# A change to a kernel

A Trainium2 kernel in raw Bass. Each change is traced through the code before it is run; then its result is given, and at the end why.

## The inputs

From the reference program:

~~~python
D_MODEL = 1024
BATCH = 1
SEQ = 256
DEPTH = 2
MEM_LEN = 256
EPS = 1e-6
GLA_HEADS = 4
GLA_DV = 96
GLA_DK = 48
GLA_QK = GLA_HEADS * GLA_DK
GLA_WIDTH = GLA_HEADS * GLA_DV
GLA_GATE_RANK = 16
GLA_TAU = 16.0
GLA_CHUNK = 64
CONV_WIDTH = 256
CONV_K = 3
MLA_HEADS = 6
MLA_NOPE = 64
MLA_ROPE = 32
MLA_V = 64
MLA_Q_RANK = 256
MLA_KV_RANK = 256
MLA_WIDTH = MLA_HEADS * MLA_V
ROPE_BASE = 10000.0
Q_BLOCK = 128
D_MIX = GLA_WIDTH + CONV_WIDTH + MLA_WIDTH
MEM_HEADS = 4
MEM_HEAD_DIM = 128
MEM_INNER = MEM_HEADS * MEM_HEAD_DIM
IN_SPLITS = (GLA_QK, GLA_QK, GLA_WIDTH, GLA_GATE_RANK, GLA_WIDTH,
             CONV_WIDTH, CONV_WIDTH, CONV_WIDTH, CONV_WIDTH,
             MLA_Q_RANK, MLA_KV_RANK, MLA_ROPE, MLA_WIDTH)
IN_WIDTH = sum(IN_SPLITS)
N_A_LAYERS = DEPTH // 2
N_B_LAYERS = DEPTH - N_A_LAYERS
D_FF = 2816
RMS_EPS = 1e-6
S5_GROUP_CH = 16
S5_GROUPS = D_MODEL // S5_GROUP_CH
S5_STATE = 64
DT_MIN = 0.001
DT_MAX = 0.1
N_HEADS = 16
HEAD_DIM = D_MODEL // N_HEADS
def setup_inputs(seed=0):
    out = dict(first_inputs(seed))
    for name, value in second_inputs(seed + 1).items():
        if name != "x":
            out[name + "_2"] = value
    return out
def setup_inputs(seed=0):
    import zlib
    import numpy as np
    out = dict(_drawn_inputs(seed))
    spreads = {}
    factors = {'gla_b_gate': 8.0,
     'gla_norm': 4.701,
     'mla_q_norm': 8.0,
     'mla_kv_norm': 8.0,
     'norm_xattn': 8.0,
     'norm_mem': 8.0,
     'ffn1_norm_2': 4.89,
     'mix_norm_2': 6.037,
     'ffn2_norm_2': 5.372,
     's5_a_re_2': 64.0,
     's5_a_im_2': 2.713,
     's5_log_dt_2': 2.806,
     's5_b_re_2': 3.773,
     's5_b_im_2': 3.841,
     's5_c_re_2': 3.835,
     's5_c_im_2': 3.807,
     'kv_norm_2': 8.0,
     'k_norm_cmp_2': 31.417,
     'k_norm_slc_2': 8.0,
     'k_norm_win_2': 8.0,
     'cmp_pos_k_2': 8.0,
     'q_norm_2': 8.0,
     'cmp_pos_v_2': 8.0}
    for name, (base, spread) in spreads.items():
        noise = np.random.default_rng([zlib.crc32(name.encode()), seed]).standard_normal(out[name].shape)
        drawn = base * np.exp(spread * noise) if base else spread * noise
        out[name] = __import__('jax').numpy.asarray(drawn.astype(out[name].dtype))
    for name, factor in factors.items():
        out[name] = (out[name] * factor).astype(out[name].dtype)
    return out
~~~

## The kernel

This version passes the check below. Parts that the changes do not touch are left out, as marked.

~~~python
import math
from contextlib import ExitStack
import numpy as np
import concourse.bass as bass
from concourse import mybir
F32 = mybir.dt.float32
F32R = mybir.dt.float32r
I32 = mybir.dt.int32
U8 = mybir.dt.uint8
ALU = mybir.AluOpType
ACT = mybir.ActivationFunctionType
AX = mybir.AxisListType
P = 128
SEQ, D, DEPTH = 256, 1024, 2
T = SEQ // P
KT = D // P
# ... lines 17 to 37 left out
FC = 256
NFC = D_FF // FC
GROUPS, STATE, GCH = 64, 64, 16
NJ = GROUPS // 2
NH, HD, NKV = 16, 64, 4
# ... lines 43 to 46 left out
ARENA = 25792
# ... lines 48 to 52 left out
RING = 6
# ... lines 54 to 65 left out
def bc(ap, axis, n):
    a = [list(x) for x in ap.ap]
    a.insert(axis, [0, n])
    return bass.AP(tensor=ap.tensor, offset=ap.offset, ap=a)
class Book:
# ... lines 71 to 76 left out
    def done(self, sem, *labels, frees=()):
        n = self.count[sem] = self.count.get(sem, 0) + 1
        for x in labels:
            assert x not in self.seen, x
            self.seen[x] = (sem, n)
        for bank in frees:
            self.new_frees.setdefault(bank, []).append((sem, n))
        return self.sems[sem], 1
    def when(self, label):
        if not self.final:
            return self.sems["weights_used"], 1
        sem, n = self.values[label]
        return self.sems[sem], n
# ... lines 90 to 94 left out
def build(nc, book, d, out, bias_rows):
    ctx = ExitStack()
    done, when = book.done, book.when
    with ctx:
# ... lines 99 to 108 left out
        f_silu = sb("f_silu", [P, T, FC])
        f_hid = sb("f_hid", [P, T, FC])
        gain = sb("gain", [P, P])
        ident = sb("ident", [P, P])
# ... lines 113 to 118 left out
        arena = sb("arena", [P, ARENA])
        psum = ctx.enter_context(nc.psum_tensor("psum", [P, 8, 512], F32))
# ... lines 121 to 198 left out
        def two_heads(v):
            return v.rearrange("p (a k) -> p a k", a=2)
# ... lines 201 to 209 left out
        for e in ("pe", "act", "dve", "pool"):
            for s in ("setup", "lift", "norm", "acc", "gla", "conv", "mla", "softmax", "mem", "s5", "nsa", "cmp"):
                sem(f"{s}_{e}")
# ... lines 213 to 229 left out
        def split(name, w, width=512):
# ... lines 231 to 264 left out
        def hi_parts(act, end):
            for u in range(conv_next["act"], min(end, N_UNITS)):
                s = u % RING
                act.wait_ge(w_landed[s], 32 * (u // RING + 1))
                if u >= RING:
                    act.wait_ge(used, u - RING + 1)
                nc.scalar.activation(w_hi[:, s, 0:size(u)], w_raw[:, s, 0:size(u)], ACT.Copy).then_inc(hi_ready, 1)
            conv_next["act"] = max(end, conv_next["act"])
        def lo_parts(dve, end):
            for u in range(conv_next["dve"], min(end, N_UNITS)):
                s = u % RING
                dve.wait_ge(hi_ready, u + 1)
                nc.vector.tensor_tensor(w_lo[:, s, 0:size(u)], w_raw[:, s, 0:size(u)],
                                        w_hi[:, s, 0:size(u)].bitcast(F32), ALU.subtract).then_inc(lo_ready, 1)
            conv_next["dve"] = max(end, conv_next["dve"])
# ... lines 280 to 282 left out
        def take(pe, pool, name):
            b = pools[pool][turn[pool] % len(pools[pool])]
            turn[pool] += 1
            free_bank(pe, b, name)
            return b
        def free_bank(pe, b, name):
            if b in holder and book.final:
                assert holder[b] in book.frees, holder[b]
                for s, n in book.frees[holder[b]]:
                    pe.wait_ge(sems[s], n)
            holder[b] = name
# ... lines 294 to 299 stand in the diff
            k, kts = x_first, sum(units[u][1] for u in range(first, first + n_units))
            for u in range(first, first + n_units):
                s = u % RING
# ... lines 303 to 327 left out
        def chunk_end(name):
            return chunks[name][0] + chunks[name][1]
        def pe_lift(pe, tag, src, n, ready, pairs=None, pool=None):
            for f in range(n // 2) if pairs is None else pairs:
# ... lines 332 to 338 left out
                last.then_inc(*done("lift_pe", f"{tag}.turned{f}"))
        def act_lift(act, tag, n, g, first=0, pairs=None):
            for f in range(n // 2) if pairs is None else pairs:
                act.wait_ge(*when(f"{tag}.turned{f}"))
# ... lines 343 to 366 left out
        def act_squares(act, tag, src, i, width, ready, junk_free):
            for x in ([] if callable(ready) else list(ready)) + list(junk_free):
                act.wait_ge(*when(x))
            for t in range(T):
                if callable(ready):
                    act.wait_ge(*when(ready(t)))
# ... lines 373 to 376 left out
        def dve_mean(dve, tag, i, n, width, ready):
            dve.wait_ge(*when(ready))
# ... lines 379 to 394 left out
        def act_root_table(act, tag, after):
            for x in after:
                act.wait_ge(*when(x))
            nc.scalar.activation(ssq[:, 119:120], ident[:, 0:1], ACT.Sqrt).then_inc(*done("norm_act", f"{tag}.table"))
        def act_norm(act, tag, i, ready, junk_free=()):
# ... lines 400 to 404 left out
        def dve_residual(dve, tag, names, before={}):
# ... lines 406 to 427 left out
        def pe_turn(pe, tag, j, job):
# ... lines 429 to 435 left out
            last.then_inc(*done("softmax_pe", f"{tag}.turned{j}"))
        def act_exp(act, tag, j, job):
            for i in range(2):
                act.wait_ge(*when(f"{tag}.max{j}"))
                if j >= len(job["slots"]):
                    act.wait_ge(*when(f"{tag}.turned{j - len(job['slots'])}"))
                nk = job["nk"]
                src = slot(j, job, 0)[:, i, 0:nk] if job["bias"] is not None else bank(f"{tag}.s{j}")[:, i * SEQ:i * SEQ + nk]
# ... lines 444 to 483 left out
        def pool_attend(pool, tag, jobs):
            for j, job in enumerate(jobs):
                pool.wait_ge(*when(f"{tag}.g{j}"))
                p = slot(j, job, 1)[:, :, 0:job["nk"]]
                nc.gpsimd.tensor_tensor(p, p, bc(soft[:, j % len(job["slots"]), 1, 1, :], 2, job["nk"]), ALU.mult
                                        ).then_inc(*done("softmax_pool", f"{tag}.p{j}.1"))
        def act_turned(act, tag, j, job):
            act.wait_ge(*when(f"{tag}.turned{j}"))
            if j >= len(job["slots"]):
                act.wait_ge(*when(f"{tag}.pv{j - len(job['slots'])}"))
# ... lines 494 to 503 stand in the diff
                if j in between:
                    between[j]()
                pe_turn(pe, tag, j, jobs[j])
                if j >= 1:
                    pe.wait_ge(*when(f"{tag}.pt_sb{j - 1}"))
                    pv(pe, j - 1).then_inc(*done("softmax_pe", f"{tag}.pv{j - 1}"))
            pe.wait_ge(*when(f"{tag}.pt_sb{n - 1}"))
            pv(pe, n - 1).then_inc(*done("softmax_pe", f"{tag}.pv{n - 1}"))
        def act_attend(act, tag, jobs, between={}):
            n = len(jobs)
            m = AHEAD
            for j in range(m):
                act_exp(act, tag, j, jobs[j])
            for j in range(n):
                if j + m < n:
                    act_exp(act, tag, j + m, jobs[j + m])
                if j in between:
                    between[j]()
                act_turned(act, tag, j, jobs[j])
        def dve_attend(dve, tag, jobs, between={}):
            n = len(jobs)
            m = AHEAD
            for j in range(m):
                dve_max(dve, tag, j, jobs[j])
            for j in range(n):
                if j in between:
                    between[j]()
                dve_scale(dve, tag, j, jobs[j])
                if j + m < n:
                    dve_max(dve, tag, j + m, jobs[j + m])
        def mla_jobs(l):
            jobs = []
# ... lines 536 to 546 left out
        def mem_jobs(l):
            jobs = []
# ... lines 549 to 566 left out
        def small_loads(eng, first):
            n = [0]
            def gain_row(r, src, c=0):
                if src.shape[-1] >= P:
                    src = src.rearrange("l (k p) -> (l k) p" if len(src.shape) == 2 else "(k p) -> k p", p=P)
                else:
                    src = src.rearrange("(k p) -> k p", k=1)
# ... lines 574 to 588 left out
            for r, name in enumerate(("q_norm", "k_norm_cmp", "k_norm_slc", "k_norm_win")):
                src = d[name][0] if name == "q_norm" else d[name]
# ... lines 591 to 612 left out
        def pool_setup(pool):
            def step(ins, label):
                ins.then_inc(*done("setup_pool", label))
                pool.wait_ge(*when(label))
# ... lines 617 to 644 left out
        def pool_zero(pool, l):
            if l:
                pool.wait_ge(*when(f"mla{l - 1}.sm.pv5"))
            for b, x in ((la, "la"), (qd, "qd"), (ki, "ki"), (ke, "ke"), (am, "am"), (qdz[0], "q0"), (qdz[1], "q1")):
                if l and x == "q0":
                    pool.wait_ge(*when(f"mem{l - 1}.sm.pv3"))
                nc.gpsimd.memset(b, 0.0).then_inc(*done("setup_pool", f"zero_{x}{l}"))
        def pe_setup(pe):
            pe.wait_ge(loads["gains_first"], GAIN_LOADS_FIRST * 16)
            pe.wait_ge(*when("ident"))
# ... lines 655 to 675 left out
        def dve_rope_tables(dve):
            def step(ins, label):
                ins.then_inc(*done("setup_dve", label))
                dve.wait_ge(*when(label))
# ... lines 680 to 685 left out
            step(nc.vector.tensor_tensor(ang, freq, bc(pos_f, 2, 16), ALU.mult), "rope_ang")
            step(nc.vector.tensor_scalar(k, ang, 1 / (2 * math.pi), MAGIC, ALU.mult, ALU.add), "rope_k0")
            step(nc.vector.tensor_scalar(k, k, MAGIC, None, ALU.subtract), "rope_k")
            step(nc.vector.scalar_tensor_tensor(r, k, -c1, ang, ALU.mult, ALU.add), "rope_r1")
            step(nc.vector.scalar_tensor_tensor(r, k, -c2, r, ALU.mult, ALU.add), "rope_r2")
            step(nc.vector.scalar_tensor_tensor(r, k, -c3, r, ALU.mult, ALU.add), "rope_r3")
# ... lines 692 to 694 left out
            step(nc.vector.scalar_tensor_tensor(r, rope_cs[:, 1], math.pi / 2, k, ALU.add, ALU.add), "rope_c0")
# ... lines 696 to 699 left out
        def pe_mem_lift(pe, l, pairs):
            pe.wait_ge(loads["x"], 16 * (l + 1))
            pe_lift(pe, f"memx{l}", nat(mix), KT, lambda f: ["ident"], pairs=pairs)
# ... lines 703 to 706 left out
        def pe_mem_kv(pe, l):
            if l == 0:
                pe_mem_lift(pe, l, range(KT // 2))
# ... lines 710 to 720 stand in the diff
                                                   src(t, 2 * a + i), ident[:])
                last.then_inc(*done("lift_pe", f"{tag}.headed{a}"))
        def heads_out(eng, who, tag, dst, n, width, label, scale=None, pairs=None):
            for a in range(n // 2) if pairs is None else pairs:
                eng.wait_ge(*when(f"{tag}.headed{a}"))
                o, i = dst[0:width, 2 * a:2 * a + 2, :], bank(f"{tag}.hb{a}")[0:width, :].rearrange("p (a k) -> p a k", a=2)
# ... lines 727 to 730 left out
                ins.then_inc(*done(f"lift_{who}", f"{label}{a}", frees=(f"{tag}.hb{a}",)))
# ... lines 732 to 877 left out
        def pe_gla_d(pe, l):
            for nm, src in (("q", qd), ("k", ki)):
# ... lines 880 to 885 left out
                last.then_inc(*done("gla_pe", f"gla{l}.{nm}turned"))
# ... lines 887 to 914 left out
        def dve_gla_e(dve, l, between={}):
# ... lines 916 to 968 left out
        def pool_gla_out(pool, l):
# ... lines 970 to 975 left out
            nc.gpsimd.tensor_tensor(g8, g8, bc(gnorm, 1, 8), ALU.mult).then_inc(*done("gla_pool", f"gla{l}.o_gain1"))
# ... lines 977 to 1054 left out
        def dve_mla_up(dve, l):
# ... lines 1056 to 1058 left out
            def rotate(tag, x1, x2, shape, o1, o2, ready):
# ... lines 1060 to 1073 left out
                nc.vector.tensor_tensor(o1, f[0], f[1], ALU.subtract).then_inc(*done("mla_dve", f"{tag}.o0"))
                nc.vector.tensor_tensor(o2, f[2], f[3], ALU.add).then_inc(*done("mla_dve", f"{tag}.o1"))
# ... lines 1076 to 1085 left out
        def pe_mla(pe, l, between):
            jobs = mla_jobs(l)
            def pv(pe, j):
# ... lines 1089 to 1102 left out
        def dve_mla_gate(dve, l, t):
            dve.wait_ge(*when(f"mla{l}.sm.r{3 * t + 2}"))
            g = cols("mgate", t).rearrange("p (a k) -> p a k", a=MLA_H)
            nc.vector.tensor_tensor(g, g, bc(mla_r[:, t], 2, MLA_V), ALU.mult).then_inc(*done("mla_dve", f"mla{l}.gate{t}"))
        def dve_mla_out(dve, l):
            a = GLA_W + CW
            dve_mla_gate(dve, l, 1)
            for t in range(T):
                dve.wait_ge(*when(f"mla{l}.gate{t}"))
                dve.wait_ge(*when(f"mla{l}.sm.pv{3 * t + 2}"))
# ... lines 1113 to 1204 left out
        def pe_mem(pe, l):
            jobs = mem_jobs(l)
# ... lines 1207 to 1210 left out
            def pv(pe, j):
# ... lines 1212 to 1229 left out
        def act_mem(act, l):
# ... lines 1231 to 1245 left out
            act_attend(act, f"mem{l}.sm", mem_jobs(l),
                       between={1: lambda: hi_parts(act, chunk_end(name) + 1), 2: lambda: hi_parts(act, chunk_end(name) + 2)})
            for t in range(T):
                act.wait_ge(*when(f"mem{l}.sm.pv{2 * t + 1}"))
# ... lines 1250 to 1259 left out
        def dve_mem(dve, l):
# ... lines 1261 to 1269 left out
            dve_attend(dve, f"mem{l}.sm", mem_jobs(l),
                       between={j: lambda n=n: lo_parts(dve, chunk_end(f"wq{l}.0") + n) for j, n in ((2, 1), (3, 2))})
# ... lines 1272 to 1307 left out
        def sp_ffn(sp, f):
            w_in, w_out = ffn_rows(f)
            u0 = ffn_first[f]
            def step_in(u, s0, c):
                for k in range(4):
# ... lines 1313 to 1315 left out
                    for i in range(2):
                        src = w_in[(2 * k + i) * P:(2 * k + i + 1) * P, :].rearrange("p (x n) -> p x n", x=2)
                        sp.dma_start(w_raw[:, s, i * 512:(i + 1) * 512].rearrange("p (x n) -> p x n", x=2),
                                     src[:, :, bass.ds(c * FC, FC)]).then_inc(w_landed[s], 16)
# ... lines 1320 to 1338 left out
        def pe_ffn(pe, f, lifted=0, hooks={}, next_lift=None):
# ... lines 1340 to 1358 left out
            def out_unit(u, s, k, first):
                pe.wait_ge(lo_ready, u + 1)
                for t in range(T):
                    xh, xl = f_hi[:, k, t * P:(t + 1) * P], f_lo[:, k, t * P:(t + 1) * P]
                    whi, wlo = w_hi[:, s, :], w_lo[:, s, :]
                    for x, w in ((xh, whi), (xh, wlo), (xl, whi)):
                        for n in range(2):
                            last = nc.tensor.matmul(psum[:, FF_ACC[2 * t + n], :], x, w[:, n * 512:(n + 1) * 512],
                                                    start=(first and w is whi and x is xh), stop=False,
                                                    skip_group_check=True)
# ... lines 1369 to 1503 left out
        def dve_ffn(dve, f, first=None, early=None, lifted=0, hooks={}, next_lift=None, next_weights=True, in_tail=None):
# ... lines 1505 to 1511 left out
            def hidden(c):
# ... lines 1513 to 1517 left out
                for t in range(T):
                    b = FF_FIRST[t] if isinstance(c, int) and c == 0 else t
                    nc.vector.scalar_tensor_tensor(f_hid[:, t, :], psum[:, b, FC:2 * FC], rstd[:, i + t:i + t + 1],
                                                   f_silu[:, t, :], ALU.mult, ALU.mult).then_inc(hid_done, 1)
            def hidden_lo(c, hi=f_hi, lo=f_lo):
                dve.wait_ge(fhi_done, c + 11 * f)
                nc.vector.tensor_tensor(lo[:, :, :], psum[:, 6, :].rearrange("p (a k) -> p a k", a=2),
                                        hi[:, :, :].bitcast(F32), ALU.subtract).then_inc(flo_done, 1)
# ... lines 1526 to 1586 left out
        NC4 = SEQ // L4
        HJ = NJ // 2
        s5_E = area("s5_E", NJ, 2, P, at=common)
        s5_D = area("s5_D", NJ, 2, P)
        s5_T = area("s5_T", NJ, L4, 2 * GCH)
        s5_cos = area("s5_cos", NJ // 4, 4 * NC4)
        s5_sT = area("s5_sT", 6, NJ)
        s5_sin = area("s5_sin", NJ // 4, 4 * NC4, at=areas["sm_p"][0])
        E0, D0, T0 = areas["s5_E"][0], areas["s5_D"][0], areas["s5_T"][0]
        half_e = NJ * P
        s5_par = area("s5_par", 16, P, at=E0 + half_e + 1024)
# ... lines 1598 to 1609 left out
        t_iota = area("t_iota", NC4, at=sum(areas["s5_cos"]) - NC4)
        pads = ((area("pad0r", HJ, L4, 2 * GCH, at=E0 + half_e), area("pad0i", HJ, L4, 2 * GCH)),
                (area("pad1r", HJ, L4, 2 * GCH, at=areas["s5_cos"][0]), area("pad1i", HJ, L4, 2 * GCH, at=T0 + 2048)))
        g_rows = [arena[:, areas[x][0]:areas[x][0] + 512] for x in ("pad0r", "pad1r")]
        half_pi, one = gain[:, 124:125], gain[:, 125:126]
        coef = area("coef", 2, 4 * NC4, at=0)
        s5_rows = area("s5_rows", SEQ)
        s5_diag = area("s5_diag", T, P)
        s5_row_both = area("s5_row_both", SEQ + NC4, at=areas["s5_rows"][0])
        s5_row_by_s = s5_row_both[:, SEQ:SEQ + NC4]
        u_by_s = w_raw[:, 2:4, :].rearrange("p a (s x) -> p a s x", s=L4)
        u_by_j = w_raw[:, 4:6, :].rearrange("p a (j x) -> p a j x", j=4)
# ... lines 1622 to 1629 stand in the diff
        sg = sm_p.rearrange("p a b c -> p a (b c)")
        for a in range(2):
            load_sem(f"s5u{a}")
            load_sem(f"s5v{a}")
        def pool_s5_loads(pool):
            pool.wait_ge(*when("mla1.mix1"))
            pool.wait_ge(*when("gla1.mix"))
            for i, nm in enumerate(("s5_a_re", "s5_a_im")):
# ... lines 1638 to 1640 left out
        def pool_s5(pool):
            pool.wait_ge(*when("final.h11"))
            for i, nm in enumerate(("s5_b_re", "s5_b_im")):
# ... lines 1644 to 1646 left out
            for i, nm in enumerate(("s5_c_re", "s5_c_im")):
                pool.dma_start(c_nat[:, i], d[nm][0].rearrange("g h p -> (g h) p").rearrange("(t r) p -> r t p", r=P)
                               ).then_inc(loads["s5b"], 16)
            def step(ins, label):
                ins.then_inc(*done("s5_pool", label))
                pool.wait_ge(*when(label))
# ... lines 1653 to 1666 left out
            def rotate(tag, out_re, out_im, x_re, x_im, y_re, y_im, shape, sign):
                t0, t1 = [s5_tmp[:, i].rearrange("p (j h) -> p j h", h=shape) for i in range(2)]
                for i, (o, a, b, f) in enumerate(((out_re, x_re, x_im, ALU.subtract if sign > 0 else ALU.add),
                                                  (out_im, x_im, x_re, ALU.add if sign > 0 else ALU.subtract))):
                    nc.gpsimd.tensor_tensor(t0, a, y_re, ALU.mult).then_inc(*done("s5_pool", f"{tag}.a{i}"))
# ... lines 1672 to 1676 left out
            for h2 in range(2):
# ... lines 1678 to 1682 left out
                for i in range(2):
                    nc.gpsimd.memset(pads[h2][i], 0.0).then_inc(*done("s5_pool", f"s5.pad0{h2}{i}"))
# ... lines 1685 to 1703 left out
            pool.dma_start(bias_rows[:, 0:SHIFTED], bc(bias_r[0:NH, 0:SKEW + 1], 1, SHIFTED)).then_inc(loads["bias_out"], 16)
# ... lines 1705 to 1707 left out
            for r in range(L4):
                for h2 in range(2):
                    js = slice(HJ * h2, HJ * h2 + HJ)
                    ar, ai = bc(s5_sT[:, 4, js], 2, 2 * GCH), bc(s5_sT[:, 5, js], 2, 2 * GCH)
                    o = [s5_D[:, js, i, 2 * GCH * r:2 * GCH * (r + 1)] for i in range(2)]
                    x = [s5_D[:, js, i, 2 * GCH * (r - 1):2 * GCH * r] if r else c_base[i][:, js] for i in range(2)]
                    rotate(f"s5.D{r}{h2}", o[0], o[1], x[0], x[1], ar, ai, 2 * GCH, -1)
                if r == 1:
                    pool.wait_ge(*when("s5.Gt1"))
                    step(nc.gpsimd.iota(t_iota, pattern=[[1, NC4]], base=0, channel_multiplier=0,
                                        allow_small_or_imprecise_dtypes=True), "s5.iota")
# ... lines 1719 to 1725 stand in the diff
            move_u(pool, 1, U_MOVES[11:16], "s5v")
            pool.wait_ge(*when("s5.rows"))
            for a in range(2):
                pool.wait_ge(loads[f"s5u{a}"], U_DONE[a][0])
                pool.wait_ge(loads[f"s5v{a}"], U_DONE[a][1])
# ... lines 1731 to 1748 stand in the diff
                pool_y_lo(pool, k)
        def pool_y_lo(pool, k):
            pool.wait_ge(*when(f"s5.hi{k}"))
            nc.gpsimd.tensor_tensor(x_lo[:, k, :], y_gelu[k], x_hi[:, k, :].bitcast(F32), ALU.subtract
                                    ).then_inc(*done("s5_pool", f"s5.lo{k}"))
# ... lines 1754 to 1765 left out
        def act_s5_params_3(act):
            act.wait_ge(*when("s5.turned"))
# ... lines 1768 to 1771 left out
        def pool_s5_params(pool, part):
            def step(ins, label):
                ins.then_inc(*done("s5_pool", label))
                pool.wait_ge(*when(label))
# ... lines 1776 to 1811 left out
        def pe_s5_params(pe):
# ... lines 1813 to 1817 left out
            nc.tensor.transpose(psum[0:NH, b, 256:256 + NBUCKET], rel_nat[0:NBUCKET, :], ident[0:NBUCKET, 0:NBUCKET]
                                ).then_inc(*done("s5_pe", "s5.turned"))
# ... lines 1820 to 1857 left out
        def s5_angles(eng, ops, sem, n):
# ... lines 1859 to 1867 left out
            ops.tensor_scalar(k, t, MAGIC, MAGIC, ALU.add, ALU.subtract).then_inc(*done(sem, f"s5.round{n}"))
            eng.wait_ge(*when(f"s5.round{n}"))
            ops.tensor_tensor(t, t, k, ALU.subtract).then_inc(*done(sem, f"s5.frac{n}"))
# ... lines 1871 to 1909 left out
        def pe_s5(pe):
# ... lines 1911 to 1922 left out
            def drive(q):
                pe.wait_ge(*when(f"s5.us{q}"))
                b = take(pe, "S", f"s5.bu{q}")
                for i in range(2):
                    for j in range(4):
                        last = nc.tensor.matmul(psum[:, b, i * 256 + j * NC4:i * 256 + (j + 1) * NC4], s5_E[:, 4 * q + j, i, :], u4[q][j],
                                                start=True, stop=True)
                last.then_inc(*done("s5_pe", f"s5.bu{q}"))
            def y_turn(q):
                pe.wait_ge(*when(f"s5.yc{q}"))
                b = take(pe, "A", f"s5.ytb{q}")
                for r in range(L4):
                    for x in range(2):
                        half = slice(NC4 * x, NC4 * x + NC4)
                        last = nc.tensor.matmul(psum[half, b, r * NC4:(r + 1) * NC4], y_chunk[q][half, r * NC4:(r + 1) * NC4],
                                                ident[half, half], start=True, stop=True)
# ... lines 1939 to 1941 left out
            for q in range(KT):
                b = take(pe, "A", f"s5.yb{q}")
                y = [psum[NC4 * x:NC4 * x + NC4, b, 0:256].rearrange("p (r a k) -> p r a k", r=L4, a=2) for x in range(2)]
                for j in BY_HALF:
                    last = nc.tensor.matmul(y[j // 2][:, :, j % 2, :], u4[q][j], s5_T[:, 4 * q + j].rearrange("p r h -> p (r h)"),
                                            start=(j % 2 == 0), stop=False, skip_group_check=True)
# ... lines 1948 to 1958 stand in the diff
                if q % 2 and q >= 3:
                    pe_y_nat(pe, q // 2 - 1)
            y_turn(KT - 1)
            pe_chunk(pe, "glu.0", lifted="s5", after={7: lambda: pe_y_nat(pe, 3)})
            pe_chunk(pe, "glu.1", after={6: lambda: pe_ffn_lift(pe, 1, [0]), 8: lambda: pe_ffn_lift(pe, 1, [1])})
        def pe_y_nat(pe, f):
            pe.wait_ge(*when(f"s5.gelu{2 * f + 1}"))
            b = take(pe, "T", f"s5.ynb{f}")
            for t in range(T):
                for c in range(2):
                    last = nc.tensor.transpose(psum[:, b, (2 * t + c) * P:(2 * t + c + 1) * P],
                                               y_gelu[2 * f + c][:, t * P:(t + 1) * P], ident[:])
# ... lines 1971 to 2030 left out
        def dve_turned(dve, f):
            dve.wait_ge(lo_ready, ffn_first[0] + 66)
            dve.wait_ge(*when(f"s5x.turned{f}"))
# ... lines 2034 to 2039 left out
        def dve_s5(dve):
# ... lines 2041 to 2044 left out
            for t in range(T):
                nc.vector.tensor_scalar(s5_diag[:, t], ident[:], rstd[:, 60 + t:61 + t], None, ALU.mult).then_inc(*done("s5_dve", f"s5.diag{t}"))
            dve.wait_ge(*when("s5.row"))
            nc.vector.tensor_copy(s5_row_both, bank("s5.rowb")[:, 0:SEQ + NC4]).then_inc(*done("s5_dve", "s5.rows", frees=("s5.rowb",)))
            dve.wait_ge(*when("s5.rows"))
            def scale_u4(q):
# ... lines 2051 to 2053 left out
                u = u_by_j[:, q // 4, :, (q % 4) * NC4:(q % 4 + 1) * NC4]
                nc.vector.tensor_tensor(u, u, bc(s5_row_by_s, 1, 4), ALU.mult).then_inc(*done("s5_dve", f"s5.us{q}"))
            for q in range(4):
                scale_u4(q)
            def products(q):
                dve.wait_ge(*when(f"s5.bu{q}"))
# ... lines 2060 to 2066 stand in the diff
                                            ).then_inc(*done("s5_dve", f"s5.m{q}.{i}", frees=((f"s5.bu{q}",) if i else ())))
            products(0)
            for q in range(KT):
                m = turned[q % 2]
                dve.wait_ge(*when(f"s5.m{q}.1"))
                nc.vector.tensor_tensor(m[:, 0, 0], m[:, 0, 0], m[:, 1, 1], ALU.add).then_inc(*done("s5_dve", f"s5.w{q}.0"))
                nc.vector.tensor_tensor(m[:, 0, 1], m[:, 0, 1], m[:, 1, 0], ALU.subtract).then_inc(*done("s5_dve", f"s5.w{q}.1"))
                dve.wait_ge(*when(f"s5.coef{q + 1}"))
                for i in range(2):
                    dve.wait_ge(*when(f"s5.w{q}.1"))
                    nc.vector.tensor_tensor_scan(m[:, 1, i], coef[:, q % 2], m[:, 0, i], 0.0, ALU.mult, ALU.add
# ... lines 2078 to 2088 left out
            for c in range(2):
# ... lines 2090 to 2093 left out
                for t in range(T):
# ... lines 2095 to 2103 left out
                    nc.vector.tensor_tensor(hv, hv, x, ALU.add).then_inc(*done("s5_dve", f"s5.h{c}{t}"))
        def dve_y(dve, k):
# ... lines 2106 to 2108 left out
            nc.vector.scalar_tensor_tensor(uT[k], uT[k], gcol["d_skip"][:, k:k + 1], y, ALU.mult, ALU.add
# ... lines 2110 to 2119 left out
        def sp_s5(sp):
            sp.wait_ge(lo_ready, ffn_first[0] + 66)
            for a in range(2):
# ... lines 2123 to 2129 stand in the diff
        top[0] = common
        kTz = area("kTz", 8, 2, SEQ)
        vn = area("vn", T, 2, NKV * HD)
# ... lines 2133 to 2161 left out
        def pool_kv(pool):
            def step(ins, label):
                ins.then_inc(*done("nsa_pool", label))
                pool.wait_ge(*when(label))
# ... lines 2166 to 2215 left out
        def pe_kv_hidden(pe):
# ... lines 2217 to 2220 left out
            for x in range(2):
                pe.wait_ge(*when(f"cmp.src{x}1"))
# ... lines 2223 to 2249 left out
        def pe_kv_last(pe):
# ... lines 2251 to 2253 left out
            nc.tensor.transpose(psum[:, b, 0:NKV * NCMP], kc_nat[0:NKV * NCMP].rearrange("p a d -> p (a d)"),
                                ident[0:NKV * NCMP, 0:NKV * NCMP]).then_inc(*done("cmp_pe", "cmp.kt"))
        def act_kv(act):
# ... lines 2257 to 2263 left out
            for t in range(T):
                nc.scalar.activation(sn[:, t].rearrange("p g (a x) -> p g a x", a=2),
                                     bc(bank(f"kv.0.t{t}").rearrange("p (g x) -> p g x", x=HD), 2, 2), ACT.Copy, scale=r(t)
                                     ).then_inc(*done("acc_act", f"kv.0.src{t}", frees=(f"kv.0.t{t}",)))
# ... lines 2268 to 2278 left out
            for f in range(2):
                for s in range(2):
# ... lines 2281 to 2283 left out
                    nc.scalar.activation(src2[HD:P, s, 2 * f:2 * f + 2, 0:SEQ - 1], b[HD:P, :, 1:SEQ], ACT.Copy
                                         ).then_inc(*done("cmp_act", f"cmp.src{s}{f}", frees=(f"cmp.sb{s}{f}",)))
# ... lines 2286 to 2294 left out
        def act_kv_hidden(act):
            act.wait_ge(*when("cmp.hid"))
            hb = bank("cmp.hb")
            nc.scalar.activation(posb, hb[:, 60:60 + P + 1:P], ACT.Copy).then_inc(*done("cmp_act", "cmp.posb"))
# ... lines 2299 to 2302 left out
            nc.scalar.activation(hid_v[:, :, :, 0:NCMP], bc(hb[:, P:P + 60].rearrange("p (g c) -> p g c", g=NKV), 2, QPK),
                                 ACT.Gelu_apprx_tanh, bias=posb[:, 1:2]).then_inc(*done("cmp_act", "cmp.hid_v", frees=("cmp.hb",)))
# ... lines 2305 to 2341 left out
        def dve_kv_first(dve):
# ... lines 2343 to 2345 left out
            nc.vector.tensor_reduce(ssq[:, RI_K:RI_K + 16], ksq, AX.X, ALU.add).then_inc(*done("nsa_dve", "nsa.kss"))
# ... lines 2347 to 2353 left out
        def dve_kv_rest(dve):
            dve_mean(dve, "cmp.k", RI_KC, 1, HD, "cmp.sq")
            dve.wait_ge(*when("nsa.hm"))
            for x in range(2):
                src = bank("cmp.ob")[:, P + x * HD:P + (x + 1) * HD]
                nc.vector.tensor_tensor(vcz[:, 8 * x:8 * x + 8, :], bc(src, 1, 8), bc(head_mask, 2, HD), ALU.mult
# ... lines 2360 to 2363 left out
        def nsa_jobs():
            assert SEQ // 64 <= 8 and SEQ <= 512
            jobs = []
            for t in range(T):
                for a in range(NH // 2):
                    for br in range(2):
                        nk = P * (t + 1)
                        jobs.append(dict(
                            nk=nk, scale=HD ** -0.5, gate=gate[:, t, 2 * a:2 * a + 2, br + 1],
                            q=[qT[HD * i:HD * i + HD, a, t * P:(t + 1) * P] for i in range(2)],
                            k=[kTz[HD * i:HD * i + HD, NKV * br + a // 2, i, 0:nk] for i in range(2)], by_rows=True,
                            late=None, bias=BT[:, 2 * a:2 * a + 2, SEQ - nk:SEQ], slots=slots_nsa, ready=[], a=a, t=t, br=br))
            return jobs
# ... lines 2377 to 2379 left out
            sp_units(sp, ffn_first[2] + 66, ffn_first[3])
        def pe_nsa(pe):
            pe_chunk(pe, "qg.0", lifted="qx", after={2: lambda: pe_lift(pe, "qx", nat(h), KT, h_ready("ff2"), pairs=[2, 3])})
# ... lines 2383 to 2393 stand in the diff
                                            kcTz[:, :, NCMP * (a // 2):NCMP * (a // 2) + n_blocks(t)], start=True, stop=True)
                last.then_inc(*done("cmp_pe", f"cmp.s{t}"))
            o_banks = [[take(pe, "A", f"nsa.o{t}{x}") for x in range(2)] for t in range(T)]
            jobs = nsa_jobs()
            def pv(pe, j):
                job = jobs[j]
                a, t, nb = job["a"], job["t"], job["nk"] // P
                for i in range(2):
                    for kb in range(nb):
                        last = nc.tensor.matmul(
                            psum[HD * i:HD * i + HD, o_banks[t][a // 4], (a % 4) * P:(a % 4 + 1) * P],
                            vn[:, kb, job["br"], HD * (a // 2):HD * (a // 2) + HD], slot(j, job, 2)[:, i * nb + kb, :],
                            start=False, stop=True, skip_group_check=True)
                return last
            def compressed_turn():
                for t in range(T):
                    pe.wait_ge(*when(f"cmp.p{t}"))
                    b = take(pe, "T", f"cmp.ptb{t}")
                    for x in range(2):
                        last = nc.tensor.transpose(psum[:, b, x * P:(x + 1) * P],
                                                   xc[:, t, 8 * x:8 * x + 8, :].rearrange("p h c -> p (h c)"), ident[:])
                    last.then_inc(*done("cmp_pe", f"cmp.pt{t}"))
            def compressed_out():
                pe.wait_ge(*when("cmp.pT1"))
                pe.wait_ge(*when("cmp.vc1"))
                for t in range(T):
                    for a in range(NH // 2):
# ... lines 2421 to 2427 stand in the diff
        def act_nsa(act):
            act_lift(act, "qx", KT, gcol["mix_norm1"])
            hi_parts(act, chunk_start("qg.0") + RING)
            act_norm(act, "qn", RI_QN, ["ff2.h11"], ["kvn.sq1"])
            act.wait_ge(*when("qn.rstd"))
            for c, (first, n) in enumerate(Q_HEADS):
                if c < 2:
                    hi_parts(act, chunk_end(f"qg.{c}") + RING - 1)
                act.wait_ge(used, chunk_end(f"qg.{c}"))
                for t in range(T):
                    r = rstd[:, RI_QN + t:RI_QN + t + 1]
                    b = bank(f"qg.{c}.t{t}")
                    nc.scalar.activation(q_nat2[:, t, HD * first:HD * (first + n)], b[:, 0:HD * n], ACT.Copy, scale=r
                                         ).then_inc(*done("nsa_act", f"nsa.q{c}{t}", frees=((f"qg.{c}.t{t}",) if c < 2 else ())))
                if c < 2:
                    act_root(act, f"nsa.q{c}", q_rows(c)[0], q_rows(c)[1])
# ... lines 2444 to 2455 stand in the diff
                nc.scalar.activation(x, x, ACT.Exp).then_inc(*done("cmp_act", f"cmp.e{t}"))
            def compressed_turned():
                for t in range(T):
# ... lines 2459 to 2465 stand in the diff
                    nc.scalar.activation(x_hi[:, 4 * x:4 * x + 4, t * P:(t + 1) * P],
                                         bank(f"nsa.o{t}{x}").rearrange("p (a k) -> p a k", a=4), ACT.Copy
                                         ).then_inc(*done("nsa_act", f"nsa.hi{t}{x}"))
# ... lines 2469 to 2471 left out
        def dve_nsa(dve):
            dve_lift(dve, "qx", KT, gcol["mix_norm1"], pairs=[1, 2, 3])
            lo_parts(dve, chunk_start("qg.0") + RING)
            dve_norm(dve, "qn", RI_QN)
            lo_parts(dve, chunk_end("qg.0") + RING - 1)
# ... lines 2477 to 2479 left out
            for c, (first, n) in enumerate(Q_HEADS):
# ... lines 2481 to 2485 left out
                nc.vector.tensor_reduce(ssq[:, i:i + rows], squares[c], AX.X, ALU.add).then_inc(*done("nsa_dve", f"nsa.qss{c}"))
# ... lines 2487 to 2489 left out
                rq = rstd[:, i:i + rows].rearrange("p (t a) -> p t a", t=T)
                for x in ((0, 4), (4, 8)) if c == 0 else ((0, n),):
# ... lines 2492 to 2498 stand in the diff
            for t in range(T):
                n = n_blocks(t)
# ... lines 2501 to 2503 left out
                nc.vector.scalar_tensor_tensor(x, bank(f"cmp.scores{t}")[:, 0:256].rearrange("p (a c) -> p a c", a=NH)[:, :, 0:n],
                                               HD ** -0.5, BT[:, :, first:first + CMP_STRIDE * (n - 1) + 1:CMP_STRIDE],
                                               ALU.mult, ALU.add).then_inc(*done("cmp_dve", f"cmp.x{t}", frees=(f"cmp.scores{t}",)))
                dve.wait_ge(*when(f"cmp.x{t}"))
# ... lines 2508 to 2513 stand in the diff
                    m, r = cm[:, 2 * t], cm[:, 2 * t + 1]
                    def step(ins, label):
                        ins.then_inc(*done("cmp_dve", label))
                        dve.wait_ge(*when(label))
                    dve.wait_ge(*when(f"cmp.e{t}"))
                    step(nc.vector.tensor_reduce(m, x, AX.X, ALU.add), f"cmp.sum{t}")
                    step(nc.vector.reciprocal(r, m), f"cmp.r{t}")
                    dve.wait_ge(*when("nsa.gate1"))
                    step(nc.vector.tensor_tensor(m, r, gate[:, t, :, 0], ALU.mult), f"cmp.g{t}")
# ... lines 2523 to 2529 stand in the diff
                    nc.vector.tensor_tensor(x_lo[:, 4 * x:4 * x + 4, t * P:(t + 1) * P],
                                            bank(f"nsa.o{t}{x}").rearrange("p (a k) -> p a k", a=4),
                                            x_hi[:, 4 * x:4 * x + 4, t * P:(t + 1) * P].bitcast(F32), ALU.subtract
# ... lines 2533 to 2539 left out
        def sp_units(sp, first, last):
            for u in range(first, last):
                src, per, n = units[u]
# ... lines 2543 to 2546 left out
                for i in range(2):
                    half = slice(i * per // 2, (i + 1) * per // 2)
                    sp.dma_start(w_raw[:, s, 0:per * n].rearrange("p (c n) -> p c n", c=per)[:, half], src[:, half]
                                 ).then_inc(w_landed[s], 16)
        @block.sync
        def _(sp):
# ... lines 2553 to 2577 left out
        def _(pool):
# ... lines 2579 to 2591 left out
        def _(pe):
# ... lines 2593 to 2608 left out
        def _(act):
# ... lines 2610 to 2627 left out
        def _(dve):
# ... lines 2629 to 2648 left out
    for _ in range(2):
# ... lines 2650 to 2661 left out
~~~

## The check

Each version is built for the chip and then run in the instruction-level simulator with its race detector on. The run must end, and the outputs must be finite and agree with the reference within bounds. A version can fail by a data race, a semaphore race, a deadlock, NaN or inf, wrong values, a read of memory that it has not written, or a refusal by the build. The simulator fills memory that was never written with NaN and refuses most reads of bytes that still belong to an earlier tile.

## Change 1, to the kernel above

~~~diff
--- before.py
+++ after.py
@@ -294,6 +294,9 @@
             book.new_banks[name] = b
         def bank(name):
             return psum[:, book.banks.get(name, 0), :]
+        def pe_busy(pe, b, n):
+            for _ in range(n):
+                nc.tensor.matmul(two_heads(psum[:, b, 0:2 * P]), ident[:], bc(ident[:], 1, 2), start=True, stop=True)
         def pe_chunk(pe, name, x_first=0, lifted=None, after={}, tiles_last=False, tiles_first=None):
             first, n_units, n = chunks[name]
             banks = [take(pe, "A", f"{name}.t{t}") for t in range(T)]
@@ -494,10 +497,12 @@
             n = 2 * job["nk"] // P
             nc.scalar.activation(slot(j, job, 2)[:, 0:n, :], bank(f"{tag}.pt{j}")[:, 0:n * P].rearrange("p (a k) -> p a k", a=n),
                                  ACT.Copy).then_inc(*done("softmax_act", f"{tag}.pt_sb{j}", frees=(f"{tag}.pt{j}",)))
-        def pe_attend(pe, tag, jobs, pv, between={}):
+        def pe_attend(pe, tag, jobs, pv, between={}, waiting={}):
             n, m = len(jobs), AHEAD + 1
             for j in range(m):
                 pe_scores(pe, tag, j, jobs[j])
+                if j in waiting:
+                    waiting[j]()
             for j in range(n):
                 if j + m < n:
                     pe_scores(pe, tag, j + m, jobs[j + m])
@@ -710,11 +715,15 @@
             pe_chunk(pe, f"memk{l}", lifted=f"memx{l}")
             pe_chunk(pe, f"memv{l}", after={2 * f + 2: lambda f=f: pe_mix_lift(pe, l, [f]) for f in range(KT // 2)})
             pe_heads(pe, f"memk{l}", lambda t, i: mk_nat[:, t, i * P:(i + 1) * P], MEM_H, P, [f"memk{l}.nat1"])
-        def pe_heads(pe, tag, src, n, width, ready):
+        def pe_heads(pe, tag, src, n, width, ready, busy={}):
             for a in range(n // 2):
+                if a in busy:
+                    b = take(pe, "T", f"{tag}.hb{a}")
+                    pe_busy(pe, b, busy[a])
                 for x in ready(a) if callable(ready) else ready if a == 0 else ():
                     pe.wait_ge(*when(x))
-                b = take(pe, "T", f"{tag}.hb{a}")
+                if a not in busy:
+                    b = take(pe, "T", f"{tag}.hb{a}")
                 for i in range(2):
                     for t in range(T):
                         last = nc.tensor.transpose(psum[0:width, b, i * SEQ + t * P:i * SEQ + (t + 1) * P],
@@ -1622,8 +1631,11 @@
         uT = [u_by_s[:, k // 4, :, (k % 4) * NC4:(k % 4 + 1) * NC4] for k in range(KT)]
         u4 = [[u_by_j[:, k // 4, j, (k % 4) * NC4:(k % 4 + 1) * NC4] for j in range(4)] for k in range(KT)]
         turned = [w_raw[:, i, :].rearrange("p (m i n) -> p m i n", m=2, i=2) for i in range(2)]
-        states = [b.rearrange("p t (a c) -> p t a c", a=4) for b in (f_silu, f_hid)]
+        by_cos = [b.rearrange("p t (a c) -> p t a c", a=4) for b in (f_silu, f_hid)]
         dead = [arena[:, E0 + q * 1024:E0 + (q + 1) * 1024] for q in range(KT)]
+        spare = arena[:, E0:E0 + 4096].rearrange("p (t w) -> p t w", t=4)
+        by_sin = {q: (spare[:, 0:2, 768:1024] if q % 2 == 0 else spare[:, 0:2, 256:512] if q == 1 else spare[:, 1:4:2, 256:512]
+                      ).rearrange("p t (a c) -> p t a c", a=4) for q in range(KT)}
         y_chunk = [x[:, 0:256] for x in dead]
         y_gelu = [x[:, 512:512 + SEQ] for x in dead]
         y_nat = [dead[2 * f][:, 0:512].rearrange("p (t n) -> p t n", t=T) for f in range(KT // 2)]
@@ -1719,7 +1731,7 @@
             s5_angles(pool, nc.gpsimd, "s5_pool", 3)
             pool.wait_ge(*when("ff0.o00"))
             for i in range(2):
-                nc.gpsimd.memset(states[i][:, :, :, 0:1], 0.0).then_inc(*done("s5_pool", f"s5.x0{i}"))
+                nc.gpsimd.memset(by_cos[i][:, :, :, 0:1], 0.0).then_inc(*done("s5_pool", f"s5.x0{i}"))
             move_u(pool, 0, U_MOVES[9:16], "s5v")
             pool.wait_ge(*when("s5n.sq1"))
             nc.gpsimd.memset(coef, 0.0).then_inc(*done("s5_pool", "s5.coef0"))
@@ -1731,18 +1743,23 @@
                 for k in range(4 * a, 4 * a + 4):
                     nc.gpsimd.tensor_tensor(uT[k].rearrange("p s c -> p c s"), uT[k].rearrange("p s c -> p c s"),
                                             s5_rows.rearrange("p (c s) -> p c s", s=L4), ALU.mult).then_inc(*done("s5_pool", f"s5.ut{k}"))
+            pool.wait_ge(*when("s5.bu1"))
+            for q in (0, 1, 3):
+                nc.gpsimd.memset(by_sin[q][:, 0, :, 0:1], 0.0).then_inc(*done("s5_pool", f"s5.s0{q}"))
             for q in range(KT):
-                m, x = turned[q % 2], states[q % 2]
+                z = turned[q % 2][:, 1].rearrange("p i (a c) -> p i a c", a=4)[:, :, :, 0:NC4 - 1]
+                c, s = by_cos[q % 2], by_sin[q]
                 pool.wait_ge(*when(f"s5.z{q}.1"))
-                for i, tab in enumerate((s5_cos, s5_sin)):
-                    nc.gpsimd.tensor_tensor(m[:, i], m[:, 1], bc(tab[:, q], 1, 2), ALU.mult).then_inc(*done("s5_pool", f"s5.p{q}.{i}"))
-                pool.wait_ge(*when(f"s5.p{q}.1"))
                 if q >= 2:
                     pool.wait_ge(*when(f"s5.y{q - 2}"))
-                for i in range(2):
-                    a, b = [m[:, c, i if c == 0 else 1 - i].rearrange("p (a c) -> p a c", a=4)[:, :, 0:NC4 - 1] for c in range(2)]
-                    nc.gpsimd.tensor_tensor(x[:, i, :, 1:NC4], a, b, ALU.add if i else ALU.subtract
-                                            ).then_inc(*done("s5_pool", f"s5.x{q}.{i}"))
+                if q == 3:
+                    pool.wait_ge(*when("s5.bu3"))
+                for i, (o, tab) in enumerate(((c, s5_cos), (s, s5_sin))):
+                    w = bc(tab[:, q].rearrange("p (a c) -> p a c", a=4)[:, :, 0:NC4 - 1], 1, 2)
+                    nc.gpsimd.tensor_tensor(o[:, :, :, 1:NC4], z, w, ALU.mult).then_inc(*done("s5_pool", f"s5.p{q}.{i}"))
+                pool.wait_ge(*when(f"s5.p{q}.1"))
+                nc.gpsimd.tensor_tensor(c[:, 0, :, 1:NC4], c[:, 0, :, 1:NC4], s[:, 1, :, 1:NC4], ALU.subtract
+                                        ).then_inc(*done("s5_pool", f"s5.x{q}"))
                 if q >= 3:
                     pool_y_lo(pool, q - 3)
             for k in range(KT - 3, KT):
@@ -1948,11 +1965,12 @@
                 last.then_inc(*done("s5_pe", f"s5.direct{q}"))
                 if q + 2 < KT:
                     drive(q + 2)
-                pe.wait_ge(*when(f"s5.x{q}.1"))
-                for i in range(2):
+                for label, x, i in ((f"s5.p{q}.1", by_cos[q % 2][:, 1], 1), (f"s5.p{q}.1", by_sin[q][:, 0], 1),
+                                    (f"s5.x{q}", by_cos[q % 2][:, 0], 0)):
+                    pe.wait_ge(*when(label))
                     for j in BY_HALF:
-                        last = nc.tensor.matmul(y[j // 2][:, :, j % 2, :], states[q % 2][:, i, j, :], s5_D[:, 4 * q + j, i, :],
-                                                start=False, stop=(i == 1), skip_group_check=True)
+                        last = nc.tensor.matmul(y[j // 2][:, :, j % 2, :], x[:, j, :], s5_D[:, 4 * q + j, i, :],
+                                                start=False, stop=(i == 0), skip_group_check=True)
                 last.then_inc(*done("s5_pe", f"s5.y{q}"))
                 if q >= 1:
                     y_turn(q - 1)
@@ -2060,7 +2078,7 @@
                 if q == 0:
                     dve.wait_ge(*when("s5.sin"))
                 if q >= 2:
-                    dve.wait_ge(*when(f"s5.x{q - 2}.1"))
+                    dve.wait_ge(*when(f"s5.p{q - 2}.1"))
                 bu = bank(f"s5.bu{q}").rearrange("p (a k) -> p a k", a=2)
                 for i, tab in enumerate((s5_cos, s5_sin)):
                     nc.vector.tensor_tensor(turned[q % 2][:, i], bu, bc(tab[:, q], 1, 2), ALU.mult
@@ -2123,7 +2141,7 @@
                 move_u(sp, a, U_MOVES[0:6])
             first = chunk_start("glu.0")
             assert first % RING == 4
-            for u, x in enumerate(("s5.direct3", "s5.direct7", "s5.x6.1", "s5.x7.1", "s5.gelu3", "s5.gelu7")):
+            for u, x in enumerate(("s5.direct3", "s5.direct7", "s5.p6.1", "s5.p7.1", "s5.gelu3", "s5.gelu7")):
                 sp.wait_ge(*when(x))
                 sp_units(sp, first + u, first + u + 1)
             sp_units(sp, first + RING, ffn_first[1])
@@ -2383,11 +2401,13 @@
             pe_chunk(pe, "qg.1")
             pe_chunk(pe, "qg.2")
             pe_heads(pe, "nsa.q", lambda t, i: q_nat2[:, t, i * P:(i + 1) * P], NH // 2, P,
-                     lambda a: [f"nsa.qn{a}"])
-            pe.wait_ge(*when("nsa.qT3"))
-            pe.wait_ge(*when("cmp.kT1"))
+                     lambda a: [f"nsa.qn{a}"], busy={3: 3})
             for t in range(T):
                 b = take(pe, "T", f"cmp.scores{t}")
+                pe_busy(pe, b, 2)
+                if t == 0:
+                    pe.wait_ge(*when("nsa.qT3"))
+                    pe.wait_ge(*when("cmp.kT1"))
                 for a in range(NH // 2):
                     o = psum[:, b, 32 * a:32 * a + 32].rearrange("p (i c) -> p i c", i=2)
                     last = nc.tensor.matmul(o[:, :, 0:n_blocks(t)], qT[:, a, t * P:(t + 1) * P],
@@ -2421,7 +2441,8 @@
                         nc.tensor.matmul(psum[:, o_banks[t][a // 4], (a % 4) * P:(a % 4 + 1) * P],
                                          vcz[:, 2 * a:2 * a + 2, :].rearrange("p i d -> p (i d)"), pcT[:, t, a // 4, :],
                                          start=(a % 4 == 0), stop=True, skip_group_check=True)
-            pe_attend(pe, "nsa.sm", jobs, pv, between={0: compressed_turn, 1: compressed_out})
+            pe_attend(pe, "nsa.sm", jobs, pv, between={0: compressed_turn, 1: compressed_out},
+                      waiting={j: lambda n=n: pe_busy(pe, o_banks[1][1], n) for j, n in enumerate((3, 2, 7))})
             pe.wait_ge(*when("nsa.lo11"))
             pe_chunk(pe, "wo_nsa.0")
             pe_chunk(pe, "wo_nsa.1", after={4: lambda: pe_ffn_lift(pe, 3, [0]), 6: lambda: pe_ffn_lift(pe, 3, [1])})
@@ -2444,12 +2465,13 @@
             q_out = lambda pairs: heads_out(act, "act", "nsa.q", qT, NH // 2, P, "nsa.qT", scale=gcol["qk"][:, 0:1], pairs=pairs)
             q_out(range(2))
             act_root(act, "nsa.q2", q_rows(2)[0], q_rows(2)[1])
-            q_out(range(2, 4))
+            q_out([2])
+            hi_parts(act, chunk_end("qg.2") + RING - 2)
+            q_out([3])
             for t in range(T):
                 nc.scalar.activation(gate[:, t], bank(f"qg.2.t{t}")[:, 3 * HD:3 * HD + 3 * NH].rearrange("p (a x) -> p a x", x=3), ACT.Sigmoid,
                                      scale=rstd[:, RI_QN + t:RI_QN + t + 1]
                                      ).then_inc(*done("nsa_act", f"nsa.gate{t}", frees=(f"qg.2.t{t}",)))
-            hi_parts(act, chunk_end("qg.2") + RING - 1)
             for t in range(T):
                 act.wait_ge(*when(f"cmp.sub{t}"))
                 x = xc[:, t, :, 0:n_blocks(t)]
@@ -2459,7 +2481,7 @@
                     act.wait_ge(*when(f"cmp.pt{t}"))
                     nc.scalar.activation(pcT[:, t], bank(f"cmp.ptb{t}")[:, 0:2 * P].rearrange("p (a k) -> p a k", a=2), ACT.Copy
                                          ).then_inc(*done("cmp_act", f"cmp.pT{t}", frees=(f"cmp.ptb{t}",)))
-            act_attend(act, "nsa.sm", nsa_jobs(), between={0: compressed_turned})
+            act_attend(act, "nsa.sm", nsa_jobs(), between={0: compressed_turned, 24: lambda: hi_parts(act, chunk_end("qg.2") + RING - 1)})
             for t in range(T):
                 act.wait_ge(*when(f"nsa.sm.pv{16 * t + 15}"))
                 for x in range(2):
@@ -2492,7 +2514,7 @@
                     q = qc[:, :, x[0]:x[1], :]
                     nc.vector.tensor_tensor(q, q, bc(rq[:, :, x[0]:x[1]], 3, HD), ALU.mult
                                             ).then_inc(*done("nsa_dve", f"nsa.qn{c + x[0] // 4 if c == 0 else c + 1}"))
-                lo_parts(dve, chunk_end(f"qg.{c}") + RING - 1)
+            lo_parts(dve, chunk_end("qg.1") + RING - 1)
             dve.wait_ge(loads["bias_in"], 16 * P // SHIFTED)
             dve.wait_ge(*when("nsa.xc0"))
             dve.wait_ge(*when("nsa.late"))
@@ -2508,6 +2530,8 @@
                 nc.vector.tensor_reduce(cm[:, 2 * t], x, AX.X, ALU.max).then_inc(*done("cmp_dve", f"cmp.max{t}"))
                 dve.wait_ge(*when(f"cmp.max{t}"))
                 nc.vector.tensor_tensor(x, x, bc(cm[:, 2 * t], 2, n), ALU.subtract).then_inc(*done("cmp_dve", f"cmp.sub{t}"))
+                if t == 0:
+                    lo_parts(dve, chunk_end("qg.2") + RING - 2)
             def compressed_scaled():
                 for t in range(T):
                     x = xc[:, t, :, 0:n_blocks(t)]
@@ -2523,7 +2547,7 @@
                     if t == 0:
                         step(nc.vector.tensor_scalar(m, m, late, None, ALU.mult), "cmp.late")
                     step(nc.vector.tensor_tensor(x, x, bc(m, 2, n_blocks(t)), ALU.mult), f"cmp.p{t}")
-            dve_attend(dve, "nsa.sm", nsa_jobs(), between={0: compressed_scaled})
+            dve_attend(dve, "nsa.sm", nsa_jobs(), between={0: compressed_scaled, 24: lambda: lo_parts(dve, chunk_end("qg.2") + RING - 1)})
             for t in range(T):
                 for x in range(2):
                     dve.wait_ge(*when(f"nsa.hi{t}{x}"))
~~~

### Trace

1. The hunks in order:
 - `pe_busy` is new: n matmuls of `ident` into columns 0:256 of a PSUM bank.
 - `pe_attend` gains `waiting`, called in the prelude of scores.
 - `pe_heads` gains `busy`: the "T" bank is taken before the `ready` waits.
 - `states` becomes `by_cos` (f_silu, f_hid), with `by_sin` in the arena at E0..E0+4096.
 - Pool: memsets and the rotation loop are rewritten; labels `s5.s0{q}`, `s5.p{q}.{i}`, `s5.x{q}`.
 - `pe_s5`: three groups of matmuls replace two.
 - DVE `products` and the SP weight loads wait on `s5.p…` in place of `s5.x….1`.
 - `pe_nsa`: busy matmuls in the T banks and in `o_banks[1][1]`; the qT3/kT1 waits move.
 - `act_nsa`: `hi_parts` to `chunk_end("qg.2") + RING - 2` between `q_out([2])` and `q_out([3])`; the last unit moves to attend job 24.
 - `dve_nsa`: `lo_parts` leaves the head loop; there are calls after it, at `t == 0`, and at attend job 24.

2. S5 arithmetic. Is the sum the same? Before, x0 = z_re·cos − z_im·sin and x1 = z_im·cos + z_re·sin. Now `c[:,0] - s[:,1]` gives x0, and PE multiplies `by_cos[:,1]` and `by_sin[:,0]` each by `s5_D[..., 1, :]`, which adds up to x1 in the accumulation. Operands are [P,2,4,63] on both sides and in the output. Equal.

3. Memory of `by_sin`. `dead[q]` is the 1024 floats of `s5_E` that `drive(q)` reads. Even q uses columns 768:1024 of dead[0] and dead[1]; q=1 uses 256:512 of dead[0] and dead[1]; q=3,5,7 use 256:512 of dead[1] and dead[3]. The waits on `s5.bu1` and, at q=3, `s5.bu3` cover those reads. `y_chunk` holds 0:256 and `y_gelu` 512:768, so they do not meet it. `y_nat[0]` covers dead[0] 0:512 and meets `by_sin[1]`, but `pe_y_nat(pe, 0)` is issued at q=3, after the matmuls of y1.
 Column 0 of plane 0 is set to zero for q=0, 1, 3; q=2,4,6 share the bytes of q=0 and q=5,7 those of q=3. Plane 0 of q=3 is plane 1 of q=1, whose products write only 1:64. Closed.

4. S5 reuse and waits. At q=2 Pool waits on `s5.y0` before it overwrites `by_cos[0]` and `by_sin[2]`; y0 comes after x0. The subtraction waits on `s5.p{q}.1`. PE meanwhile reads `by_cos[:,1]` and `by_sin[:,0]`, while Pool writes `by_cos[:,0]`: disjoint. `products(2)` overwrites `turned[0]`, whose last Pool readers are the p products, so `s5.p0.1` suffices. SP reloads slots 0 and 1 after p6.1 and p7.1: the same reason. Closed.

5. `pe_busy` in T banks. `take` emits the waits for the old holder before the junk is written. Transposes rewrite all 512 columns of `nsa.q.hb3`; score matmuls have `start=True` and only their own columns are read. For `o_banks[1][1]` the junk sets bits, but `compressed_out` at a=4 has `start=(a % 4 == 0)`. The Trainium skill's page on PSUM states that this clears the bits of the whole bank on the quadrants written, so a=5..7 overwrite. The junk is issued in the prelude, ahead of `between[1]` and pv0. Closed.

6. DVE head loop. Can c=2 starve for `lo_parts`? Write E0, E1, E2 for the ends of qg.0, qg.1, qg.2. The printed call before the loop reaches E0+5. The widths follow from the heads: c=0 has 8 heads, qg.2 has `3 * HD` columns of queries plus 48 gates (240), and qg.1 has the other 5 heads (320). At 1024 floats a slot, 3 and 4 k-tiles fit, giving 3 + 2 = 5 units, so E2 = E0+5 would just fit. The body of `chunk` is left out, so this is not settled and no fault is claimed.

7. `hi_parts` up to E2+4. Its last unit is E2+3, which waits for `used` ≥ E2−2; PE runs qg.2 before `pe_heads`, so this can be met. DVE's `lo_parts` at `t == 0` reaches the same E2+4, with ACT's conversion issued before `q_out([3])`, on which the scores already depend. Closed. After this both `conv_next` entries stand at E2+4, and unit E2+4 is left to job 24.

8. Job 24. Do ACT and DVE agree about the order? First the size of AHEAD: `pe_attend` runs `for j in range(m): pe_scores(pe, tag, j, jobs[j])` with m = AHEAD+1, also for the mem jobs, whose highest label is `pv3`; 4 jobs bound AHEAD at 3. The NSA jobs number 2·8·2 = 32, so 24+AHEAD ≤ 27 < 32.
 DVE in `dve_attend`: the prelude does max 0..AHEAD−1; trip j does `between[j]()`, then `dve_scale(j)`, then `dve_max(j + m)`. On reaching `between[24]`, the maxima issued are 0..23+AHEAD. There `lo_parts(dve, chunk_end("qg.2") + RING - 1)` processes u = E2+4 with `dve.wait_ge(hi_ready, u + 1)`, that is E2+5.
 ACT in `act_attend`: trip j does `act_exp(j + m)` first, then `between[j]()`. On trip 24 `act_exp(24+AHEAD)` begins with `act.wait_ge(*when(f"{tag}.max{j}"))` for j = 24+AHEAD. Only after that does `between[24]` issue the `hi_parts` that makes `hi_ready` E2+5.

9. Could something else break the circle? `max{24+AHEAD}` comes from `dve_max` on trip 24, behind the blocked wait in DVE's own queue. The body of `dve_max` is left out, but its call is the place where that job's maximum is made. From `q_out([2])` to `act_attend`, `hi_ready` is raised only by `hi_parts`, in unit order; ACT's lines there are printed and convert no unit beyond E2+3. The `min(end, N_UNITS)` does not remove unit E2+4, since the `wo_nsa` chunks and a later feed-forward follow.
 So DVE waits for ACT's conversion of unit E2+4, and ACT waits for DVE's `max{24+AHEAD}`: a cycle. The mem stage shows the workable spacing: ACT converts at `between` 1 and 2, while DVE subtracts at 2 and 3, one trip later. With the same key 24 on both engines that trip is missing.

10. Weighing. S5, the busy matmuls and the moved waits close as printed; the head loop's unit count is unsettled. The circle at job 24 does not depend on timing: it is met on every schedule, late in the NSA attention, with nothing in the printed changes failing earlier. The forecast is a deadlock between ACT and DVE at attend job 24.

Verdict before the run: it deadlocks (chance of passing: 4 in 100).

### Result

The version deadlocked.

~~~text
DeadlockException: Deadlock detected!
simulate(): machine quiescent with 16 timeline(s) still parked — deadlock:
  core 0 I-10396: parked on SemWait { wait: SyncWait { sync_type: semaphore, id: 145, ant_name: Some("softmax_dve"), wait_mode: sem_ge_imm, wait_value: Some(180), wait_reg: None }, receive_overhead_ns: 4 }
  core 0 I-1065: parked on SemWait { wait: SyncWait { sync_type: semaphore, id: 106, ant_name: Some("weights_hi"), wait_mode: sem_ge_imm, wait_value: Some(338), wait_reg: None }, receive_overhead_ns: 0 }
  core 0 I-12541: parked on SemWait { wait: SyncWait { sync_type: semaphore, id: 106, ant_name: Some("weights_hi"), wait_mode: sem_ge_imm, wait_value: Some(338), wait_reg: None }, receive_overhead_ns: 7 }
  core 0 I-1871: parked on SemWait { wait: SyncWait { sync_type: semaphore, id: 145, ant_name: Some("softmax_dve"), wait_mode: sem_ge_imm, wait_value: Some(178), wait_reg: None }, receive_overhead_ns: 35 }
[cut]
~~~

## Trying a fix

Steps 8 and 9 found it. One of the two `weights_hi` waits for 338 is likely DVE's for unit E2+4; the `softmax_dve` wait for 180 likely ACT's for `max{24+AHEAD}`. The list is cut. DVE's unit must come one trip after ACT's, as in mem.

~~~diff
--- before.py
+++ after.py
@@ -2548,5 +2548,5 @@
                         step(nc.vector.tensor_scalar(m, m, late, None, ALU.mult), "cmp.late")
                     step(nc.vector.tensor_tensor(x, x, bc(m, 2, n_blocks(t)), ALU.mult), f"cmp.p{t}")
-            dve_attend(dve, "nsa.sm", nsa_jobs(), between={0: compressed_scaled, 24: lambda: lo_parts(dve, chunk_end("qg.2") + RING - 1)})
+            dve_attend(dve, "nsa.sm", nsa_jobs(), between={0: compressed_scaled, 25: lambda: lo_parts(dve, chunk_end("qg.2") + RING - 1)})
             for t in range(T):
                 for x in range(2):
~~~

DVE now issues job 24's scale and `max{24+AHEAD}` before it waits for unit E2+4. ACT can finish that exponential and convert the unit, whose slot was used by qg.2 long before, so trip 25 proceeds. Of 32 jobs, 25 exists. No count or memory changes. The remaining risk is a fault that the deadlock hid: a race in the S5 rewrite or at the end of the attention, or the values; the trace closed the printed ones. Chance of passing: 88 in 100.

The patched version passed the check.

The passing run confirms that the circle is gone and that nothing behind it fails (not run on a chip). The patch cures the fault; DVE's subtraction comes one job later than the change placed it. "DVE's unit must come one trip after ACT's" is too narrow: any later trip lets `dve_max` go first, and key 23 in `act_attend` would serve as well. The engines behind 338 and 180 were inferred, as "likely" says.

## Why change 1 failed

The rule comes from the code: each queue waits in program order, so a wait may not stand ahead of the work that its own producer needs. Before the change both engines converted this unit ahead of the attention loops, so no `max` wait lay between the two conversions. A chip would hang too: the Trainium skill's page on debugging hangs lists unsatisfiable semaphore waits as a cause (chip not run).

The trace in hindsight. The forecast was right. Steps 8 and 9 decided it, setting the order inside `act_attend` against that inside `dve_attend` for the shared key 24. The bound also holds: AHEAD is at most 3, so 24+AHEAD is at most 27, and the 32 jobs reach it.

Step 6 left a doubt that rested on the omitted body of `chunk`: whether the head loop starves without its `lo_parts`. The patched version keeps that edit and passes, so that doubt is settled for the simulator; the S5 and busy-matmul edits passed with it, none of them tested alone. Step 9 assumed from its call that the omitted `dve_max` makes the maximum; a parked `softmax_dve` wait agrees.

To carry over. When dependent work is hung on trips of two engines' loops, check on each side whether the hook runs before or after that trip's look-ahead step. Where the consumer's hook stands ahead of a result that the producer awaits before its own hook, move the consumer's hook to a later trip or the producer's to an earlier one.
